# A change to a kernel

A Trainium2 kernel in raw Bass. Each change is traced through the code before it is run; then its result is given, and at the end why.

## The inputs

From the reference program:

~~~python
D_MODEL = 1024
BATCH = 1
SEQ = 1024
DEPTH = 2
GRID_W = 64
CTX_LEN = 256
RET_HEADS = 8
RET_DK = 64
RET_DV = 64
QK_WIDTH = RET_HEADS * RET_DK
RET_WIDTH = RET_HEADS * RET_DV
CONV_CH = 512
CONV_WIDTH = 31
MIX_WIDTH = RET_WIDTH + CONV_CH
D_FF = 4 * D_MODEL
CHUNK = 128
ROPE_BASE = 10000.0
LN_EPS = 1e-5
DEEPNORM_ALPHA = (2 * DEPTH) ** 0.25
DEEPNORM_BETA = (8 * DEPTH) ** -0.25
Q_OFF = 0
K_OFF = Q_OFF + QK_WIDTH
V_OFF = K_OFF + QK_WIDTH
G_OFF = V_OFF + RET_WIDTH
A_OFF = G_OFF + RET_WIDTH
B_OFF = A_OFF + CONV_CH
IN_WIDTH = B_OFF + CONV_CH
kernel_name = 'hybrid_retention_conformer_dit'
_drawn_inputs = setup_inputs
def setup_inputs(seed: int = 0) -> dict:
    key = jax.random.key(seed)
    ks = jax.random.split(key, 22)
    f32 = jnp.float32
    def nrm(k, shape, s):
        return jax.random.normal(k, shape, f32) * s
    base_rate = jnp.log(-jnp.log1p(-(2.0 ** (-5.0 - jnp.arange(RET_HEADS, dtype=f32)))))
    v_scale = jnp.ones((IN_WIDTH,), f32).at[V_OFF:G_OFF].set(DEEPNORM_BETA)
    return {
        'x': nrm(ks[0], (BATCH, SEQ, D_MODEL), 1.0),
        'c': nrm(ks[1], (BATCH, D_MODEL), 1.0),
        'ctx': nrm(ks[2], (BATCH, CTX_LEN, D_MODEL), 1.0),
        'c_ctx': nrm(ks[3], (D_MODEL,), 1.0),
        'w_ada': nrm(ks[4], (DEPTH, D_MODEL, 6 * D_MODEL), 0.5 * D_MODEL ** -0.5),
        'b_ada': nrm(ks[5], (DEPTH, 6 * D_MODEL), 0.01),
        'w_in': nrm(ks[6], (DEPTH, D_MODEL, IN_WIDTH), D_MODEL ** -0.5) * v_scale,
        'ret_log_rate_fwd': base_rate + nrm(ks[7], (DEPTH, RET_HEADS), 0.1),
        'ret_log_rate_bwd': base_rate + nrm(ks[8], (DEPTH, RET_HEADS), 0.1),
        'ret_gn_w': 1.0 + nrm(ks[9], (DEPTH, RET_WIDTH), 0.02),
        'ret_gn_b': nrm(ks[10], (DEPTH, RET_WIDTH), 0.02),
        'conv_w': nrm(ks[11], (DEPTH, CONV_WIDTH, CONV_CH), CONV_WIDTH ** -0.5),
        'conv_b': nrm(ks[12], (DEPTH, CONV_CH), 0.02),
        'conv_ln_w': 1.0 + nrm(ks[13], (DEPTH, CONV_CH), 0.02),
        'conv_ln_b': nrm(ks[14], (DEPTH, CONV_CH), 0.02),
        'w_out': nrm(ks[15], (DEPTH, MIX_WIDTH, D_MODEL), DEEPNORM_BETA * MIX_WIDTH ** -0.5),
        'ln1_w': 1.0 + nrm(ks[16], (DEPTH, D_MODEL), 0.02),
        'ln1_b': nrm(ks[17], (DEPTH, D_MODEL), 0.02),
        'w_ff1': nrm(ks[18], (DEPTH, D_MODEL, D_FF), D_MODEL ** -0.5),
        'w_ff2': nrm(ks[19], (DEPTH, D_FF, D_MODEL), DEEPNORM_BETA * D_FF ** -0.5),
        'ln2_w': 1.0 + nrm(ks[20], (DEPTH, D_MODEL), 0.02),
        'ln2_b': nrm(ks[21], (DEPTH, D_MODEL), 0.02),
    }
def setup_inputs(seed=0):
    import zlib
    import numpy as np
    out = dict(_drawn_inputs(seed))
    spreads = {}
    factors = {'b_ada': 6.312,
     'ret_log_rate_fwd': 22.648,
     'ret_log_rate_bwd': 22.712,
     'ret_gn_w': 41.925,
     'ret_gn_b': 41.938,
     'conv_b': 8.0,
     'conv_ln_w': 34.129,
     'conv_ln_b': 34.402}
    for name, (base, spread) in spreads.items():
        noise = np.random.default_rng([zlib.crc32(name.encode()), seed]).standard_normal(out[name].shape)
        drawn = base * np.exp(spread * noise) if base else spread * noise
        out[name] = jnp.asarray(drawn.astype(out[name].dtype))
    for name, factor in factors.items():
        out[name] = (out[name] * factor).astype(out[name].dtype)
    return out
~~~

## The kernel

This version passes the check below. Parts that the changes do not touch are left out, as marked.

~~~python
from contextlib import ExitStack
import numpy as np
import concourse.bass as bass
from concourse import mybir
from concourse.alu_op_type import AluOpType as ALU
F32 = mybir.dt.float32
F32R = mybir.dt.float32r
ACT = mybir.ActivationFunctionType
AX = mybir.AxisListType
P = 128
D = 1024
KT = D // P
DEPTH = 2
CTX_TILES, LAT_TILES = 2, 8
NT = CTX_TILES + LAT_TILES
NTOK = NT * P
HEADS, DK = 8, 64
PAIRS = HEADS // 2
# ... lines 19 to 24 left out
EPS = 1e-5
# ... lines 26 to 31 left out
IN_UNITS, OUT_UNITS = 24, 8
# ... lines 33 to 40 left out
UNIT_OF = {group: sum(2 if kind == "AB" else 4 for kind, _ in GROUPS[:i]) for i, group in enumerate(GROUPS)}
# ... lines 42 to 48 left out
def mix_in_plan(layer):
# ... lines 50 to 60 left out
        return max(n for n, st in enumerate(steps) if st[:2] == (kind, group[1]))
# ... lines 62 to 68 left out
    rows = []
    while n < len(steps) or posts or len(valued) < PAIRS * len(tiles) or ada or rows:
# ... lines 71 to 87 left out
        else:
# ... lines 89 to 97 left out
            if ada and not evacs:
                plan.append(("ada", *ada[0]))
                g, half = ada.pop(0)
# ... lines 101 to 139 left out
def shape_constants():
# ... lines 141 to 143 left out
    cols = np.stack([-(i + 1), -(P - i), -(P - 1 - i), -i], axis=1)
# ... lines 145 to 149 left out
    one = np.ones((CTX_TILES * P, DK // 2), f)
    rope = np.stack([np.concatenate([one, cos]), np.concatenate([0 * one, sin])], axis=1)
    rope = rope.reshape(NT, P, 2, DK // 2).transpose(1, 0, 2, 3)
    const = np.concatenate([np.eye(P, dtype=f), -np.maximum(dist, 0), -np.maximum(-dist, 0), cols], axis=1)
    return {"const_cols": np.ascontiguousarray(const, dtype=f),
            "const_rope": np.ascontiguousarray(rope, dtype=f)}
def layer_counts(l):
    n = len(tiles_of(l))
    runs = len(chunks_of(l))
    conv_steps, q_tiles, ret_steps = 4 * runs, PAIRS * NT, PAIRS * n
    t_in, t_mlp = (1 + runs if l else runs) * KT, runs * KT
    hidden, shares = 2 * runs * NBLK, 2 * n * NBLK
# ... lines 162 to 175 stand in the diff
        rot_part=4 * q_tiles, rot_done=2 * q_tiles,
# ... lines 177 to 183 stand in the diff
    for name in "y_done y_read y_add".split():
        counts[name] = shares
    pairs = {"g_st": 8 * ret_steps, "o_st": 8 * ret_steps}
    pairs.update({name: 8 * n for name in "o_in g_in cv_in res_in".split()})
    return counts, pairs
def build(nc, x, c, ctx, c_ctx, w_ada, b_ada, w_in, rate_f, rate_b, gn_w, gn_b, conv_w, conv_b,
          cln_w, cln_b, w_out, ln1_w, ln1_b, w_ff1, w_ff2, ln2_w, ln2_b, const_cols, const_rope, out):
    es = ExitStack()
    with es:
        es.enter_context(nc.allow_non_contiguous_dma(reason="small per-channel columns"))
        def sb(name, shape, dt=F32):
            return es.enter_context(nc.sbuf_tensor(name, shape, dt))
        def sem(name):
            return es.enter_context(nc.semaphore(name))
        ada_d = nc.dram_tensor("ada_rows", (DEPTH, 2, 6 * D), F32, kind="Internal").ap()
        o_d = nc.dram_tensor("retention_rows", (DEPTH, NTOK, 512), F32, kind="Internal").ap()
# ... lines 200 to 205 left out
        x_hi, x_lo = x_hl[:, 0], x_hl[:, 1]
# ... lines 207 to 211 left out
        KEEP, Y_SIZE = 656, 6400
        WORK = KEEP + NT * D + Y_SIZE
        work = sb("work", [P, WORK])
# ... lines 215 to 227 left out
        keep = carver(0, KEEP)
        ident = keep(P)
        expo = keep(4)
        neg_half = keep(16)
        decay = keep(2, HEADS)
        q_dec = keep(HEADS, 2)
        k_dec = keep(HEADS, 2)
        k_dec_raw = keep(HEADS, 2)
        c_dec = keep(2, PAIRS)
        cw = keep(4, TAPS)
        cb = keep(4)
        modc = keep(4, 2, KT)
        bn = keep(2, 12)
        mv = keep(2, 2)
        rs = keep(2, 1)
# ... lines 243 to 249 stand in the diff
        m = carver(XA, WORK)
        v_sb = m(NT, P)
        qk_t = m(NT, 2, P)
        kv_u = m(NT, 2, DK)
        state = m(NT, 2, DK)
        u_t = m(2, UT)
        acc = m(NTOK)
        rope = m(NT, 2, DK // 2)
        masks = m(HEADS, P)
# ... lines 259 to 268 left out
        o_out = m(2, P)
        sig = m(512)
        dist = inter.rearrange("p (a b) -> p a b", b=P)
# ... lines 272 to 278 stand in the diff
        sq = y(512)
        z_t = y(512)
        ln1_rows = work[:, YA:YA + 2 * D].rearrange("p (a b) -> p a b", b=D)
        y = carver(YA, WORK)
        gate2 = y(2, D)
# ... lines 284 to 286 left out
        ln2_rows = work[:, YA + 2 * D:YA + 4 * D].rearrange("p (a b) -> p a b", b=D)
# ... lines 288 to 290 left out
        banks = [es.enter_context(nc.psum_tensor(f"bank{i}", [P, 512], F32)) for i in range(8)]
        ps_proj = banks[0:PROJ_BANKS]
# ... lines 293 to 302 left out
        dve_chain, out_st = sem("dve_chain"), sem("out_st")
        x_st = sem("x_st")
        counts, pairs = layer_counts(0)
        S = {name: sem(name) for name in counts}
# ... lines 307 to 314 left out
        BEFORE = [counted_before(l) for l in range(DEPTH)]
# ... lines 316 to 344 left out
        def fetch(act, parity, parts):
            for cols, src in parts:
                dst = raw[:, parity, cols]
                if len(src.shape) == 3:
                    dst = dst.rearrange("p (a b) -> p a b", b=src.shape[2])
# ... lines 350 to 358 left out
        def unit_released(eng, l, u):
            s0 = BEFORE[l]
            if u < IN_UNITS:
                kind, i = group = group_of_unit(u)
                part = u - UNIT_OF[group]
# ... lines 364 to 368 left out
            else:
                g, part = (u - IN_UNITS) // 4, u % 4
# ... lines 371 to 405 left out
        def project(pe, l, u0, t, out_ps, first_tile, last_tile, done, part=slice(0, 512)):
            cols = slice(t * P, (t + 1) * P)
# ... lines 408 to 431 left out
        def beside_ln1(l):
            T, k, turns = tiles_of(l), 0, []
# ... lines 434 to 464 left out
                eng.wait_ge(S["ln1_done"], BEFORE[l]["ln1_done"] + tiles_of(l).index(t_last) + 1)
# ... lines 466 to 477 left out
        def row_of(l, p, t):
            T = tiles_of(l)
            return p * len(T) + T.index(t)
        block = es.enter_context(nc.Block())
        @block.sync
        def _(sp):
# ... lines 484 to 491 left out
            def ada_stored(groups):
                for par in range(2):
                    sp.wait_ge(ada_st[par], 16 * (groups // 2))
            def modulation(l, which, done):
                for i, sec in enumerate((0, 1, 3, 4)[2 * which:2 * which + 2]):
                    for cd in range(2):
                        sp.dma_start(modc[:, 2 * which + i, cd, :], ada_d[l, cd, sec * D:(sec + 1) * D].rearrange("(k p) -> p k", p=P)).then_inc(done, 16)
            def small_loads(l):
                for d, rate in enumerate((rate_f, rate_b)):
# ... lines 501 to 506 stand in the diff
                if g >= ADA_BUFS:
                    sp.wait_ge(ada_row, g - ADA_BUFS + 1)
                ada_load(sp, g)
                ada_bias_load(sp, g)
                if g == ADA_BUFS:
                    sp.dma_start(X[:, 0:CTX_TILES, :], ctx.rearrange("a (t p) d -> p (a t) d", p=P)).then_inc(S["x_in"], 16)
                    sp.dma_start(X[:, CTX_TILES:, :], x.rearrange("a (t p) d -> p (a t) d", p=P)).then_inc(S["x_in"], 16)
# ... lines 514 to 518 left out
            for l in range(DEPTH):
                s0, T = BEFORE[l], tiles_of(l)
                n = len(T)
                if l == 0:
                    small_loads(l)
                else:
                    for i, (t0, nt) in enumerate(chunks_of(DEPTH - 1)):
                        ln_source_ready(sp, l, 0, t0 + nt - 1)
                        rows_at = slice((t0 - CTX_TILES) * P, (t0 - CTX_TILES + nt) * P)
                        sp.dma_start(x_d[rows_at, :].rearrange("(t p) d -> p t d", p=P), X[:, t0:t0 + nt, :]).then_inc(x_st, 16)
                sp.wait_ge(S["split_in"], s0["split_in"] + N_IN0)
                if l:
# ... lines 531 to 536 stand in the diff
                for a in plan:
                    if a[0] == "evac" and steps[a[1]][0] == "Q":
                        _, p, t = steps[a[1]]
                        if has_query(l, t):
                            sp.wait_ge(S["evac_q"], s0["evac_q"] + queries_before(l, q) + 1)
                            sp.dma_start(g_d[l, t * P:(t + 1) * P, p * P:(p + 1) * P], g_out[:, q % 2, :]).then_inc(S["g_st"][q % 2], 16)
                        q += 1
# ... lines 544 to 551 stand in the diff
                            sp.wait_ge(S["conv_op"], s0["conv_op"] + (ct + 1) * TAPS * R)
                            c0 = conv_ranges(l)[0][0]
# ... lines 554 to 559 stand in the diff
                    sp.wait_ge(S["g_st"][par], s0["g_st"] + 16 * (n * PAIRS // 2))
                    sp.wait_ge(S["o_st"][par], s0["o_st"] + 16 * (n * PAIRS // 2))
                sp.wait_ge(S["cv_st"], s0["cv_st"] + 64)
                def residual(j):
                    t = T[j]
                    sp.wait_ge(S["mixtr_done"], s0["mixtr_done"] + j + 1)
# ... lines 566 to 569 left out
                    elif t < CTX_TILES:
# ... lines 571 to 573 left out
                    sp.dma_start(X[:, t, :], src).then_inc(S["res_in"][j % 2], 16)
                for j in range(n):
                    t = T[j]
                    if j >= 2:
                        sp.wait_ge(S["mix_a"], s0["mix_a"] + j - 1)
                        sp.wait_ge(S["cvt_done"], s0["cvt_done"] + j - 1)
                    sp.dma_start(X[:, t, 0:512], o_d[l, t * P:(t + 1) * P, :]).then_inc(S["o_in"][j % 2], 16)
                    sp.dma_start(g_in[:, j % 2, :], g_d[l, t * P:(t + 1) * P, :]).then_inc(S["g_in"][j % 2], 16)
                    sp.dma_start(cv_in[:, j % 2, :, :], cv_d[l, :, :, t * P:(t + 1) * P].rearrange("c p n -> p c n")).then_inc(S["cv_in"][j % 2], 16)
                    if j == 3:
                        for g in range(ada_all - ADA_LATE, ada_all):
# ... lines 585 to 591 stand in the diff
                        modulation(l, 1, S["mod2_in"])
                    if j >= 2:
                        residual(j - 2)
                residual(n - 2)
                residual(n - 1)
                for cd in range(2):
                    sp.dma_start(g_in[:, cd, :], ada_d[l, cd, 2 * D + 512:3 * D].partition_broadcast(P)).then_inc(S["gate_in"], 16)
                for i, r in enumerate((ln1_w, ln1_b)):
                    sp.dma_start(ln1_rows[:, i, :], r[l].partition_broadcast(P)).then_inc(S["gate_in"], 16)
                sp.wait_ge(S["ln1_done"], s0["ln1_done"] + n)
                for cd in range(2):
                    sp.dma_start(gate2[:, cd, :], ada_d[l, cd, 5 * D:6 * D].partition_broadcast(P)).then_inc(S["gate2_in"], 16)
                sp.wait_ge(S["h_split"], s0["h_split"] + 2 * len(chunks_of(l)) * NBLK)
                for i, r in enumerate((ln2_w, ln2_b)):
                    sp.dma_start(ln2_rows[:, i, :], r[l].partition_broadcast(P)).then_inc(S["gate2_in"], 16)
                if l + 1 < DEPTH:
                    small_loads(l + 1)
                if l == DEPTH - 1:
                    for j, t in enumerate(T):
                        sp.wait_ge(S["ln2_done"], s0["ln2_done"] + j + 1)
                        sp.dma_start(out[0, (t - CTX_TILES) * P:(t - CTX_TILES + 1) * P, :], X[:, t, :]).then_inc(out_st, 16)
            sp.wait_ge(out_st, 16 * LAT_TILES)
        @block.tensor
        def _(pe):
# ... lines 616 to 631 left out
            for l in range(DEPTH):
                s0, T = BEFORE[l], tiles_of(l)
# ... lines 634 to 636 left out
                def project_step(i):
# ... lines 638 to 645 left out
                    s, cols = slot_of(u), slice(t0 * P, (t0 + nt) * P)
# ... lines 647 to 667 left out
                for a in plan:
# ... lines 669 to 699 left out
                        nc.tensor.matmul(ps_sc[:, 0:2 * P], qk_t[:, t, 1, :], q_diag[:, r % 2, :], start=True, stop=True).then_inc(S["score_done"], 1)
# ... lines 701 to 709 left out
                        nc.tensor.matmul(ps_o[:, P:3 * P], qk_t[:, t, 0, :], s_diag[:, r % 2, :], start=True, stop=True).then_inc(S["val_done"], 1)
                    elif a[0] == "ada":
                        _, g, half = a
# ... lines 713 to 717 left out
                for st in range(n + 3):
                    if st < n:
# ... lines 720 to 722 left out
                        elif st == 0:
                            pe.wait_ge(S["post_evac"], s0["post_evac"] + n * PAIRS)
                            pe.wait_ge(S["u_evac"], s0["u_evac"] + NT * PAIRS)
                            pe.wait_ge(S["prob_done"], s0["prob_done"] + n * PAIRS)
                            pe.wait_ge(S["comb_b"], s0["comb_b"] + n * PAIRS)
# ... lines 728 to 730 left out
                        mm.then_inc(S["cvt_done"], 1)
                        if st < ADA_LATE:
                            for half in range(2):
                                ada_products(pe, ADA_FIRST + ADA_TAIL * (l + 1) - ADA_LATE + st, half)
                    j = st - 3
                    if j >= 0:
                        pe.wait_ge(S["mix_lo"], s0["mix_lo"] + j + 1)
                        if j >= 2:
                            pe.wait_ge(S["z_read"], s0["z_read"] + j - 1)
                        project(pe, l, IN_UNITS, T[j], ps_z[j % 2][:, :], j == 0, j == n - 1, S["z_done"])
# ... lines 741 to 747 stand in the diff
                            pe.wait_ge(ada_row, ADA_FIRST + ADA_TAIL * (l + 1) - ADA_LATE)
                        for k in range(KT):
                            mm = nc.tensor.transpose(ps_m[k // 4][:, (k % 4) * P:(k % 4 + 1) * P], X[:, T[j], k * P:(k + 1) * P], ident)
                        mm.then_inc(S["mixtr_done"], 1)
                for j, steps_now in enumerate(beside_ln1(l)):
                    if j < n:
                        pe.wait_ge(S["z_read"], s0["z_read"] + n + j - 1)
                        project(pe, l, IN_UNITS + 4, T[j], ps_z[j % 2][:, :], j == 0, j == n - 1, S["z_done"])
# ... lines 756 to 760 left out
                def hidden(b, ci, first):
                    t0, nt = chunks[ci]
                    for f in range(2):
# ... lines 764 to 768 left out
                        cols = slice(t0 * P, (t0 + nt) * P)
# ... lines 770 to 778 left out
                def share(b, first):
                    for ti, t in enumerate(T):
                        for half in range(2):
# ... lines 782 to 789 left out
                            for f in range(2):
                                wc = slice(half * 512, (half + 1) * 512)
                                cols = slice(t * P, (t + 1) * P)
# ... lines 793 to 806 left out
        def _(act):
# ... lines 808 to 816 left out
            def modulate_step(l, which, j):
# ... lines 818 to 823 left out
                nc.scalar.activation(mod32[:, j % 2, 0:n * P], tr_bank(which, j)[:, 0:n * P], ACT.Identity,
                                     bias=modc[:, 2 * which, cd, k:k + 1], scale=modc[:, 2 * which + 1, cd, k:k + 1]).then_inc(S["mod_in"], 1)
            for l in range(DEPTH):
                s0, T = BEFORE[l], tiles_of(l)
# ... lines 828 to 840 left out
                for a in plan:
                    if a[0] == "load":
                        load(l, a[1])
                    elif a[0] == "masks":
# ... lines 845 to 852 left out
                        for h in range(2):
                            rows64 = slice(h * DK, (h + 1) * DK)
                            last = nc.scalar.activation(c_dec[rows64, :, :], decay[rows64, :, h::2], ACT.Exp, scale=-float(P))
# ... lines 856 to 897 left out
                    elif a[0] == "post":
# ... lines 899 to 906 left out
                        for h in range(2):
                            r64 = slice(h * DK, (h + 1) * DK)
                            last = nc.scalar.activation(kv_u[r64, t, :, :], ps_u[r64, h * P:(h + 1) * P].rearrange("p (a b) -> p a b", b=DK), ACT.Copy)
                        last.then_inc(S["u_evac"], 1)
                    elif a[0] == "scores":
                        _, p, t = a
                        r = row_of(l, p, t)
                        if r >= 2:
                            act.wait_ge(S["score_done"], s0["score_done"] + r - 1)
                        act.wait_ge(S["post_evac"], s0["post_evac"] + r + 1)
                        for h in range(2):
                            r64 = slice(h * DK, (h + 1) * DK)
                            last = nc.scalar.activation(q_diag[r64, r % 2, h * P:(h + 1) * P], qk_t[r64, t, 0, :], ACT.Copy)
                        last.then_inc(S["qd_done"], 1)
                    elif a[0] == "values":
                        _, p, t = a
                        r = row_of(l, p, t)
                        act.wait_ge(S["scan_op"], s0["scan_op"] + 2 * NT * (p + 1))
                        if r >= 2:
                            act.wait_ge(S["val_done"], s0["val_done"] + r - 1)
                        for h in range(2):
# ... lines 928 to 954 stand in the diff
                load(l, IN_UNITS + 7)
                load(l, IN_UNITS + OUT_UNITS)
                load(l, IN_UNITS + OUT_UNITS + 1)
                act.wait_ge(S["one_added"], s0["one_added"] + 2)
                for turn, steps_now in enumerate(beside_ln1(l)):
# ... lines 960 to 1010 left out
        def _(pool):
            nc.gpsimd.memset(neg_half, -0.5).then_inc(half_set, 1)
            pool.wait_ge(half_set, 1)
            for l in range(DEPTH):
                s0, T = BEFORE[l], tiles_of(l)
# ... lines 1016 to 1024 left out
                for a in plan:
                    if a[0] == "load":
                        split_low(pool, l, a[1])
                    elif a[0] == "evac" and steps[a[1]][0] == "Q":
# ... lines 1029 to 1036 left out
                        dst = qk_rot[:, q % 2, :].rearrange("p (h f e) -> p h f e", h=4, e=2)
                        tmp = rot_tmp.rearrange("p (h f e) -> p h f e", h=4, e=2)
                        if not has_query(l, t):
                            src, dst, tmp = (piece[:, 2:] for piece in (src, dst, tmp))
                        half = [P, 4 if has_query(l, t) else 2, DK // 2]
# ... lines 1042 to 1045 left out
                        for e in range(2):
                            nc.gpsimd.tensor_tensor(dst[:, :, :, e], src[:, :, :, e], cos, ALU.mult).then_inc(S["rot_part"], 1)
                            nc.gpsimd.tensor_tensor(tmp[:, :, :, e], src[:, :, :, 1 - e], sin, ALU.mult).then_inc(S["rot_part"], 1)
                        pool.wait_ge(S["rot_part"], s0["rot_part"] + 4 * (q + 1))
                        nc.gpsimd.tensor_tensor(dst[:, :, :, 0], dst[:, :, :, 0], tmp[:, :, :, 0], ALU.subtract).then_inc(S["rot_done"], 1)
                        nc.gpsimd.tensor_tensor(dst[:, :, :, 1], dst[:, :, :, 1], tmp[:, :, :, 1], ALU.add).then_inc(S["rot_done"], 1)
# ... lines 1052 to 1054 left out
                        kd = k_dec_raw if (l == DEPTH - 1 and t < CTX_TILES) else k_dec
                        by_head = [P, 2, 2, DK]
                        nc.gpsimd.tensor_tensor(v_dec.rearrange("p (h d e) -> p h d e", h=2, d=2),
# ... lines 1058 to 1073 stand in the diff
                        pool.wait_ge(S["gn_aff"], s0["gn_aff"] + 2 * st + 2)
                        pool.wait_ge(S["silu_g"], s0["silu_g"] + st + 1)
                        nc.gpsimd.tensor_tensor(o, o, g_in[:, st % 2, :], ALU.mult).then_inc(S["mix_a"], 1)
# ... lines 1077 to 1080 left out
                def layer_norm_part(ln, done, ln_rows):
                    for st in range(n + 2):
                        if st < n:
# ... lines 1084 to 1086 left out
                            nc.gpsimd.tensor_tensor(rs[:, st % 2, :], mv[:, st % 2, 1:2], neg_half[:, 0:1], ALU.pow).then_inc(S[ln + "_pow"], 1)
# ... lines 1088 to 1112 left out
        def _(dve):
            chained = [0]
            def link(ins):
                chained[0] += 1
                ins.then_inc(dve_chain, 1)
                dve.wait_ge(dve_chain, chained[0])
# ... lines 1119 to 1125 left out
            def split_step(l, which, j):
                s0, base = BEFORE[l], N_IN0 * which
                t0, n, k = in_chunks(l, which)[j]
                cols = slice(t0 * P, (t0 + n) * P)
# ... lines 1130 to 1141 left out
            def ln_shift(l, j, ln):
                dve.wait_ge(S[ln + "_pow"], BEFORE[l][ln + "_pow"] + j + 1)
                nc.vector.scalar_tensor_tensor(shift[:, j % 2, :], mv[:, j % 2, 0:1], -1.0, rs[:, j % 2, :], ALU.mult, ALU.mult).then_inc(S[ln + "_shift"], 1)
            def ln_weight(l, j, ln, ln_rows):
                if by_vector(ln, j):
                    dve.wait_ge(S[ln + "_act"], BEFORE[l][ln + "_act"] + j + 1)
                    xt = X[:, tiles_of(l)[j], :]
                    nc.vector.tensor_tensor(xt, xt, ln_rows[:, 0, :], ALU.mult).then_inc(S[ln + "_x"], 1)
            for l in range(DEPTH):
                s0, T = BEFORE[l], tiles_of(l)
                n = len(T)
                dve.wait_ge(S["small_in"], s0["small_in"] + 96)
                nc.vector.tensor_scalar(modc[:, 1, :, :], modc[:, 1, :, :], 1.0, None, ALU.add).then_inc(S["one_added"], 1)
# ... lines 1155 to 1160 left out
                nc.vector.memset(u_t[:, :, mid:mid + 2 * REACH], 0.0)
                link(nc.vector.memset(u_t[:, :, UT - REACH:UT], 0.0))
                steps, plan = PLANS[l]
# ... lines 1164 to 1169 stand in the diff
                    if a[0] == "evac" and steps[a[1]][0] == "A":
                        i = a[1]
                        _, ct, r = steps[i]
# ... lines 1173 to 1178 left out
                        nc.vector.tensor_tensor(u_t[:, ct % 2, at:at + nt * P], ps_proj[i % PROJ_BANKS][:, 0:nt * P], sig[:, 0:nt * P], ALU.mult).then_inc(S["glu_done"], 1)
                    elif a[0] == "ada_row":
                        ada_bias(a[1])
                    elif a[0] == "masks":
                        dve.wait_ge(S["rope_in"], s0["rope_in"] + 32)
# ... lines 1184 to 1186 left out
                        for h in range(HEADS):
                            link(nc.vector.tensor_scalar(masks[:, h, :], dist[:, 1, :], decay[:, 1, h:h + 1], None, ALU.mult))
                            last = nc.vector.scalar_tensor_tensor(masks[:, h, :], dist[:, 0, :], decay[:, 0, h:h + 1], masks[:, h, :], ALU.mult, ALU.add)
# ... lines 1190 to 1207 left out
                    elif a[0] == "scores":
# ... lines 1209 to 1213 left out
                        nc.vector.tensor_tensor(probs[:, r % 2, :], ps_sc[:, 0:2 * P], masks[:, 2 * p:2 * p + 2, :].rearrange("p a b -> p (a b)"), ALU.mult).then_inc(S["prob_done"], 1)
                    elif a[0] == "values":
                        _, p, t = a
                        r = row_of(l, p, t)
                        dve.wait_ge(S["val_done"], s0["val_done"] + r + 1)
                        if r:
                            dve.wait_ge(S["comb_done"], s0["comb_done"] + r)
                        by_dir = inter.rearrange("p (h d e) -> p h d e", h=2, d=2)
                        nc.vector.tensor_tensor(inter.rearrange("p (a e) -> p a e", e=DK), ps_o[:, P:3 * P].rearrange("p (a e) -> p a e", e=DK),
                                                q_dec[:, 2 * p:2 * p + 2, :].rearrange("p a b -> p (a b)").unsqueeze(2).to_broadcast([P, 4, DK]), ALU.mult).then_inc(S["comb_a"], 1)
                        dve.wait_ge(S["comb_a"], s0["comb_a"] + r + 1)
                        nc.vector.tensor_tensor(by_dir[:, :, 0, :], ps_o[:, 0:P].rearrange("p (h e) -> p h e", h=2),
                                                by_dir[:, :, 0, :], ALU.add).then_inc(S["comb_b"], 1)
                        dve.wait_ge(S["comb_b"], s0["comb_b"] + r + 1)
                        if r >= 2:
# ... lines 1229 to 1239 stand in the diff
                            (tap, r), before = chain[i], s0["conv_op"] + ct * TAPS * R + i
                            if i == 2 * TAPS - 2 and ct:
                                dve.wait_ge(S["cv_st"], s0["cv_st"] + 16 * ct)
# ... lines 1243 to 1246 left out
                            if tap == 0:
                                if ct or i > 1:
                                    dve.wait_ge(S["conv_op"], before - (i == 1))
                                nc.vector.tensor_scalar(acc_ps, taps_in, wcol, cb[:, ct:ct + 1], ALU.mult, ALU.add).then_inc(S["conv_op"], 1)
                            else:
# ... lines 1252 to 1284 stand in the diff
                    if j >= 0:
                        dve.wait_ge(S["z_done"], s0["z_done"] + j + 1)
                        dve.wait_ge(S["res_in"][j % 2], s0["res_in"] + 16 * (j // 2 + 1))
                        nc.vector.tensor_tensor(z_t, banks[2 + j % 2][:, :], gate_row[:, cond_of(T[j]), :], ALU.mult).then_inc(S["z_read"], 1)
                        dve.wait_ge(S["z_read"], s0["z_read"] + j + 1)
                        link(nc.vector.scalar_tensor_tensor(X[:, T[j], 0:512], X[:, T[j], 0:512], ALPHA, z_t, ALU.mult, ALU.add))
                    j = st - 1
# ... lines 1292 to 1299 stand in the diff
                dve.wait_ge(S["mod2_in"], s0["mod2_in"] + 64)
                nc.vector.tensor_scalar(modc[:, 3, :, :], modc[:, 3, :, :], 1.0, None, ALU.add).then_inc(S["one_added"], 1)
                for st, steps_now in enumerate(beside_ln1(l)):
                    if st < n:
                        dve.wait_ge(S["z_done"], s0["z_done"] + n + st + 1)
                        nc.vector.tensor_tensor(z_t, banks[2 + st % 2][:, :], g_in[:, cond_of(T[st]), :], ALU.mult).then_inc(S["z_read"], 1)
                        dve.wait_ge(S["z_read"], s0["z_read"] + n + st + 1)
                        link(nc.vector.scalar_tensor_tensor(X[:, T[st], 512:D], X[:, T[st], 512:D], ALPHA, z_t, ALU.mult, ALU.add))
                        row_stats(st % 2, T[st], S["ln_var"])
                    if 1 <= st <= n:
                        ln_shift(l, st - 1, "ln")
# ... lines 1311 to 1316 left out
                def hidden(b, j, first):
                    t0, nt = chunks[j // 2]
                    cols = slice(t0 * P, (t0 + nt) * P)
# ... lines 1320 to 1387 left out
~~~

## The check

Each version is built for the chip and then run in the instruction-level simulator with its race detector on. The run must end, and the outputs must be finite and agree with the reference within bounds. A version can fail by a data race, a semaphore race, a deadlock, NaN or inf, wrong values, a read of memory that it has not written, or a refusal by the build. The simulator fills memory that was never written with NaN and refuses most reads of bytes that still belong to an earlier tile.

## Change 1, to the kernel above

~~~diff
--- before.py
+++ after.py
@@ -162,14 +162,14 @@
     each = {
         1: "kdec_done mask_arg mask_exp zero_set",
         2: "dec_op one_added",
-        n: "scaled cvt_done cnorm cn_var cn_pow conv_aff gn_cent gn_var gn_pow gn_norm mix_a mix_b mixtr_done "
-           "cn_shift mix_hi mix_lo silu_g sq_done ln_var ln_pow ln_shift ln_act ln1_done ln2_var ln2_pow ln2_shift "
+        n: "scaled cvt_done cnorm cn_var cn_pow mix_a mixtr_done "
+           "cn_shift mix_act mix_hi mix_lo silu_g ln_var ln_pow ln_shift ln_act ln1_done ln2_var ln2_pow ln2_shift "
            "ln2_act ln2_done",
         n // 2: "ln_x ln_own ln2_x ln2_own",
     }
     counts = {name: k for k, names in each.items() for name in names.split()}
     counts.update(
-        x_in=0 if l else 32, small_in=96, mod2_in=64, conv_in=80, rope_in=32, rows_in=96, gate_in=64, gate2_in=64, cv_st=64,
+        x_in=0 if l else 32, small_in=96, mod2_in=64, conv_in=112, rope_in=32, rows_in=64, gate_in=64, gate2_in=64, cv_st=64,
         tr_in=t_in + t_mlp, hi_in=t_in + t_mlp, mod_in=t_in + t_mlp, split_in=t_in + t_mlp, gn_aff=2 * n,
         proj_done=2 * conv_steps + q_tiles, post_evac=ret_steps,
         sig_done=conv_steps, glu_done=conv_steps, conv_op=4 * TAPS * runs, scan_op=2 * NT * PAIRS,
@@ -177,7 +177,7 @@
         z_done=2 * n, z_read=2 * n)
     for name in "qk_ready v_ready vdec_done u_done u_evac".split():
         counts[name] = q_tiles
-    for name in "evac_q qd_done sd_done score_done prob_done val_done comb_a comb_b comb_done".split():
+    for name in "evac_q qd_done sd_done score_done prob_done val_done comb_a comb_b comb_done o_var o_pow o_norm".split():
         counts[name] = ret_steps
     for name in "h_done relu_done h_sq h_high h_split".split():
         counts[name] = hidden
@@ -243,7 +243,11 @@
         shift = keep(2, 1)
         cond = keep(KT, 2)
         cond_s = keep(KT, 2)
-        gstat = keep(2, 3 * HEADS)
+        ostat = keep(2, 12)
+        omv = keep(2, 2, 2)
+        ors = keep(2, 2)
+        clnw = keep(4)
+        clnb = keep(4)
         XA = KEEP
         YA = XA + NT * D
         X = work[:, XA:YA].rearrange("p (t d) -> p t d", d=D)
@@ -272,7 +276,8 @@
         ident_s = o_out[:, 0, :]
         mod32 = carver(YA + 4096, WORK)(2, 512)
         y = carver(YA, WORK)
-        rows = y(4, 512)
+        rows = y(2, 512)
+        conv_act = y(2, 512)
         gate_row = y(2, 512)
         g_in = y(2, 512)
         cv_in = y(2, 4, P)
@@ -501,6 +506,8 @@
                     sp.dma_start(decay[:, d, :], rate[l].partition_broadcast(P)).then_inc(S["small_in"], 16)
                 modulation(l, 0, S["small_in"])
                 sp.dma_start(cb, conv_b[l].rearrange("(k p) -> p k", p=P)).then_inc(S["conv_in"], 16)
+                sp.dma_start(clnw, cln_w[l].rearrange("(k p) -> p k", p=P)).then_inc(S["conv_in"], 16)
+                sp.dma_start(clnb, cln_b[l].rearrange("(k p) -> p k", p=P)).then_inc(S["conv_in"], 16)
                 for ct in range(4):
                     sp.dma_start(cw[:, ct, :], conv_w[l, :, ct * P:(ct + 1) * P].rearrange("w p -> p w")).then_inc(S["conv_in"], 16)
             for g in range(ADA_FIRST):
@@ -531,6 +538,9 @@
                     sp.wait_ge(x_st, 32)
                 sp.dma_start(dist, const_cols[:, P:3 * P].rearrange("p (a b) -> p a b", b=P)).then_inc(S["rope_in"], 16)
                 sp.dma_start(rope, const_rope).then_inc(S["rope_in"], 16)
+                def retention_store(r, p, t):
+                    sp.wait_ge(S["o_norm"], s0["o_norm"] + r + 1)
+                    sp.dma_start(o_d[l, t * P:(t + 1) * P, p * P:(p + 1) * P], o_out[:, r % 2, :]).then_inc(S["o_st"][r % 2], 16)
                 steps, plan = PLANS[l]
                 q = 0
                 R = len(conv_ranges(l))
@@ -544,8 +554,9 @@
                     if a[0] == "values":
                         _, p, t = a
                         r = row_of(l, p, t)
-                        sp.wait_ge(S["comb_done"], s0["comb_done"] + r + 1)
-                        sp.dma_start(o_d[l, t * P:(t + 1) * P, p * P:(p + 1) * P], o_out[:, r % 2, :]).then_inc(S["o_st"][r % 2], 16)
+                        if r:
+                            retention_store(r - 1, *before)
+                        before = (p, t)
                     if a[0] == "taps":
                         _, ct, a0, a1 = a
                         if a1 == TAPS * R:
@@ -554,6 +565,7 @@
                             sp.dma_start(cv_d[l, ct, :, c0:], acc[:, c0:]).then_inc(S["cv_st"], 16)
                     if a[0] == "ada_row":
                         ada_store(a[1])
+                retention_store(n * PAIRS - 1, *before)
                 ada_all = ADA_FIRST + ADA_TAIL * (l + 1)
                 ada_stored(ada_all - ADA_LATE)
                 for par in range(2):
@@ -585,7 +597,7 @@
                             ada_store(g)
                         ada_stored(ada_all)
                     if j == 1:
-                        for i, r in enumerate((gn_w, gn_b, cln_w, cln_b)):
+                        for i, r in enumerate((gn_w, gn_b)):
                             sp.dma_start(rows[:, i, :], r[l].partition_broadcast(P)).then_inc(S["rows_in"], 16)
                         for cd in range(2):
                             sp.dma_start(gate_row[:, cd, :], ada_d[l, cd, 2 * D:2 * D + 512].partition_broadcast(P)).then_inc(S["rows_in"], 16)
@@ -741,7 +753,7 @@
                     j = st - 1
                     if 0 <= j < n:
                         pe.wait_ge(S["mix_a"], s0["mix_a"] + j + 1)
-                        pe.wait_ge(S["mix_b"], s0["mix_b"] + j + 1)
+                        pe.wait_ge(S["cnorm"], s0["cnorm"] + j + 1)
                         if j:
                             pe.wait_ge(S["mix_lo"], s0["mix_lo"] + j)
                         else:
@@ -928,27 +940,29 @@
                             r64 = slice(h * DK, (h + 1) * DK)
                             last = nc.scalar.activation(s_diag[r64, r % 2, h * P:(h + 1) * P].rearrange("p (a b) -> p a b", b=DK), state[r64, t, :, :], ACT.Copy)
                         last.then_inc(S["sd_done"], 1)
+                act.wait_ge(S["conv_in"], s0["conv_in"] + 112)
                 for st in range(n + 2):
                     if st < n:
                         act.wait_ge(S["g_in"][st % 2], s0["g_in"] + 16 * (st // 2 + 1))
                         nc.scalar.activation(g_in[:, st % 2, :], g_in[:, st % 2, :], ACT.Silu).then_inc(S["silu_g"], 1)
-                        act.wait_ge(S["gn_cent"], s0["gn_cent"] + st + 1)
-                        if st:
-                            act.wait_ge(S["gn_var"], s0["gn_var"] + st)
-                        nc.scalar.activation(sq, X[:, T[st], 0:512], ACT.Square).then_inc(S["sq_done"], 1)
+                    j = st - 1
+                    if 0 <= j < n:
+                        act.wait_ge(S["mixtr_done"], s0["mixtr_done"] + j + 1)
+                        if j >= 2:
+                            act.wait_ge(S["mix_lo"], s0["mix_lo"] + j - 1)
+                        for k in range(4):
+                            last = nc.scalar.activation(conv_act[:, j % 2, k * P:(k + 1) * P], banks[1][:, k * P:(k + 1) * P], ACT.Silu,
+                                                        bias=clnb[:, k:k + 1], scale=clnw[:, k:k + 1])
+                        last.then_inc(S["mix_act"], 1)
+                    if st < n:
                         act.wait_ge(S["cn_shift"], s0["cn_shift"] + st + 1)
                         nc.scalar.activation(X[:, T[st], 512:D], banks[4 + st % 2][:, :], ACT.Identity,
                                              bias=shift[:, st % 2, :], scale=rs[:, st % 2, :]).then_inc(S["cnorm"], 1)
-                    j = st - 1
                     if 0 <= j < n:
-                        act.wait_ge(S["mixtr_done"], s0["mixtr_done"] + j + 1)
-                        for half in range(2):
-                            dst = x_hi[:, 4 * half:4 * half + 4, T[j] * P:(T[j] + 1) * P]
-                            last = nc.scalar.activation(dst, banks[half][:, :].rearrange("p (a b) -> p a b", b=P), ACT.Copy)
-                        last.then_inc(S["mix_hi"], 1)
-                    if st < n:
-                        act.wait_ge(S["conv_aff"], s0["conv_aff"] + st + 1)
-                        nc.scalar.activation(X[:, T[st], 512:D], X[:, T[st], 512:D], ACT.Silu).then_inc(S["mix_b"], 1)
+                        cols = slice(T[j] * P, (T[j] + 1) * P)
+                        nc.scalar.activation(x_hi[:, 0:4, cols], banks[0][:, :].rearrange("p (a b) -> p a b", b=P), ACT.Copy)
+                        act.wait_ge(S["mix_act"], s0["mix_act"] + j + 1)
+                        nc.scalar.activation(x_hi[:, 4:8, cols], conv_act[:, j % 2, :].rearrange("p (a b) -> p a b", b=P), ACT.Copy).then_inc(S["mix_hi"], 1)
                     if st in (1, 2):
                         load(l, IN_UNITS + 3 + st)
                 load(l, IN_UNITS + 6)
@@ -1058,16 +1072,18 @@
                                                 v_sb[:, t, :].rearrange("p (h e) -> p h e", h=2).unsqueeze(2).to_broadcast(by_head),
                                                 kd[:, 2 * p:2 * p + 2, :].unsqueeze(3).to_broadcast(by_head), ALU.mult).then_inc(S["vdec_done"], 1)
                         q += 1
+                    elif a[0] == "values":
+                        r = row_of(l, *a[1:])
+                        pool.wait_ge(S["o_var"], s0["o_var"] + r + 1)
+                        nc.gpsimd.tensor_tensor(ors[:, r % 2, :], omv[:, r % 2, :, 1], neg_half[:, 0:2], ALU.pow).then_inc(S["o_pow"], 1)
                 for st in range(n + 1):
                     if st < n:
                         pool.wait_ge(S["cn_var"], s0["cn_var"] + st + 1)
                         nc.gpsimd.tensor_tensor(rs[:, st % 2, :], mv[:, st % 2, 1:2], neg_half[:, 0:1], ALU.pow).then_inc(S["cn_pow"], 1)
-                        pool.wait_ge(S["gn_var"], s0["gn_var"] + st + 1)
-                        nc.gpsimd.tensor_tensor(gstat[:, st % 2, 2 * HEADS:], gstat[:, st % 2, HEADS:2 * HEADS], neg_half[:, 0:HEADS], ALU.pow).then_inc(S["gn_pow"], 1)
                         o = X[:, T[st], 0:512]
                         if st == 0:
-                            pool.wait_ge(S["rows_in"], s0["rows_in"] + 96)
-                        pool.wait_ge(S["gn_norm"], s0["gn_norm"] + st + 1)
+                            pool.wait_ge(S["rows_in"], s0["rows_in"] + 64)
+                        pool.wait_ge(S["o_in"][st % 2], s0["o_in"] + 16 * (st // 2 + 1))
                         nc.gpsimd.tensor_tensor(o, o, rows[:, 0, :], ALU.mult).then_inc(S["gn_aff"], 1)
                         pool.wait_ge(S["gn_aff"], s0["gn_aff"] + 2 * st + 1)
                         nc.gpsimd.tensor_tensor(o, o, rows[:, 1, :], ALU.add).then_inc(S["gn_aff"], 1)
@@ -1164,6 +1180,12 @@
                 qn, bs, as_ = ([sum(st[0] == kind for st in steps[:i]) for i in range(len(steps) + 1)] for kind in "QBA")
                 runs = conv_ranges(l)
                 R = len(runs)
+                def head_norm(r):
+                    dve.wait_ge(S["o_pow"], s0["o_pow"] + r + 1)
+                    for h in range(2):
+                        part = o_out[:, r % 2, h * DK:(h + 1) * DK]
+                        last = nc.vector.tensor_scalar(part, part, omv[:, r % 2, h, 0:1], ors[:, r % 2, h:h + 1], ALU.subtract, ALU.mult)
+                    last.then_inc(S["o_norm"], 1)
                 F_ORDER = list(range(NT))
                 B_ORDER = [1, 0] + list(range(NT - 1, CTX_TILES - 1, -1))
                 for a in plan:
@@ -1229,11 +1251,25 @@
                             dve.wait_ge(S["o_st"][r % 2], s0["o_st"] + 16 * (r // 2))
                         nc.vector.tensor_tensor(o_out[:, r % 2, :].rearrange("p (h e) -> p h e", h=2), by_dir[:, :, 0, :],
                                                 by_dir[:, :, 1, :], ALU.add).then_inc(S["comb_done"], 1)
+                        if r:
+                            head_norm(r - 1)
+                        dve.wait_ge(S["comb_done"], s0["comb_done"] + r + 1)
+                        if r >= 2:
+                            dve.wait_ge(S["o_norm"], s0["o_norm"] + r - 1)
+                        for h in range(2):
+                            nc.vector.bn_stats(ostat[:, r % 2, 6 * h:6 * h + 6], o_out[:, r % 2, h * DK:(h + 1) * DK]).then_inc(dve_chain, 1)
+                        chained[0] += 2
+                        dve.wait_ge(dve_chain, chained[0])
+                        for h in range(2):
+                            nc.vector.bn_aggr(omv[:, r % 2, h, :], ostat[:, r % 2, 6 * h:6 * h + 6]).then_inc(dve_chain, 1)
+                        chained[0] += 2
+                        dve.wait_ge(dve_chain, chained[0])
+                        nc.vector.tensor_scalar(omv[:, r % 2, :, 1], omv[:, r % 2, :, 1], EPS, None, ALU.add).then_inc(S["o_var"], 1)
                     elif a[0] == "taps":
                         _, ct, a0, a1 = a
                         chain, lat = conv_chain(l), R - 2
                         if (ct, a0) == (0, 0):
-                            dve.wait_ge(S["conv_in"], s0["conv_in"] + 80)
+                            dve.wait_ge(S["conv_in"], s0["conv_in"] + 112)
                         if a0 == 0:
                             dve.wait_ge(S["glu_done"], s0["glu_done"] + (ct + 1) * R)
                         for i in range(a0, a1):
@@ -1252,33 +1288,18 @@
                                 dve.wait_ge(S["conv_op"], before - (1 if r >= lat else 0))
                                 into = acc[:, at:at + w] if tap == TAPS - 1 else acc_ps
                                 nc.vector.scalar_tensor_tensor(into, taps_in, wcol, acc_ps, ALU.mult, ALU.add).then_inc(S["conv_op"], 1)
+                head_norm(n * PAIRS - 1)
+                dve.wait_ge(S["rows_in"], s0["rows_in"] + 64)
                 for st in range(n + 3):
                     if st < n:
                         t, par = T[st], st % 2
                         ps = banks[4 + par]
-                        o = X[:, t, 0:512].rearrange("p (h e) -> p h e", h=HEADS)
-                        xc = X[:, t, 512:D]
-                        mean, var, rstd = (gstat[:, par, i * HEADS:(i + 1) * HEADS] for i in range(3))
                         dve.wait_ge(S["cvt_done"], s0["cvt_done"] + st + 1)
                         link(nc.vector.bn_stats(bn[:, par, 0:6], ps[:, :]))
                         link(nc.vector.bn_aggr(mv[:, par, :], bn[:, par, 0:6]))
                         nc.vector.tensor_scalar(mv[:, par, 1:2], mv[:, par, 1:2], EPS, None, ALU.add).then_inc(S["cn_var"], 1)
-                        dve.wait_ge(S["o_in"][par], s0["o_in"] + 16 * (st // 2 + 1))
-                        link(nc.vector.tensor_reduce(mean, o, AX.X, ALU.add))
-                        link(nc.vector.tensor_scalar(mean, mean, 1.0 / DK, None, ALU.mult))
-                        nc.vector.tensor_tensor(o, o, mean.unsqueeze(2).to_broadcast([P, HEADS, DK]), ALU.subtract).then_inc(S["gn_cent"], 1)
                         dve.wait_ge(S["cn_pow"], s0["cn_pow"] + st + 1)
                         nc.vector.scalar_tensor_tensor(shift[:, par, :], mv[:, par, 0:1], -1.0, rs[:, par, :], ALU.mult, ALU.mult).then_inc(S["cn_shift"], 1)
-                        dve.wait_ge(S["sq_done"], s0["sq_done"] + st + 1)
-                        link(nc.vector.tensor_reduce(var, sq.rearrange("p (h e) -> p h e", h=HEADS), AX.X, ALU.add))
-                        nc.vector.tensor_scalar(var, var, 1.0 / DK, EPS, ALU.mult, ALU.add).then_inc(S["gn_var"], 1)
-                        if st == 0:
-                            dve.wait_ge(S["rows_in"], s0["rows_in"] + 96)
-                        dve.wait_ge(S["cnorm"], s0["cnorm"] + st + 1)
-                        link(nc.vector.tensor_tensor(xc, xc, rows[:, 2, :], ALU.mult))
-                        nc.vector.tensor_tensor(xc, xc, rows[:, 3, :], ALU.add).then_inc(S["conv_aff"], 1)
-                        dve.wait_ge(S["gn_pow"], s0["gn_pow"] + st + 1)
-                        nc.vector.tensor_tensor(o, o, rstd.unsqueeze(2).to_broadcast([P, HEADS, DK]), ALU.mult).then_inc(S["gn_norm"], 1)
                     if 1 <= st <= ADA_LATE:
                         ada_bias(ADA_FIRST + ADA_TAIL * (l + 1) - ADA_LATE + st - 1)
                     j = st - 3
@@ -1292,8 +1313,8 @@
                     if 0 <= j < n:
                         dve.wait_ge(S["mix_hi"], s0["mix_hi"] + j + 1)
                         cols = slice(T[j] * P, (T[j] + 1) * P)
-                        for half in range(2):
-                            last = nc.vector.tensor_tensor(x_lo[:, 4 * half:4 * half + 4, cols], banks[half][:, :].rearrange("p (a b) -> p a b", b=P),
+                        for half, exact in enumerate((banks[0], conv_act[:, j % 2, :])):
+                            last = nc.vector.tensor_tensor(x_lo[:, 4 * half:4 * half + 4, cols], exact[:, :].rearrange("p (a b) -> p a b", b=P),
                                                            x_hi[:, 4 * half:4 * half + 4, cols].bitcast(F32), ALU.subtract)
                         last.then_inc(S["mix_lo"], 1)
                 dve.wait_ge(S["gate_in"], s0["gate_in"] + 64)
~~~

### Trace

1. Hunks in order.
- Counts: names such as mix_b, gn_cent, gn_var, gn_pow, gn_norm, conv_aff and sq_done go. mix_act, o_var, o_pow and o_norm come. conv_in becomes 112 and rows_in 64.
- Keep carver: gstat (48 words) becomes ostat, omv, ors, clnw and clnb.
- Y carver: `rows = y(4, 512)` becomes `rows = y(2, 512)` and `conv_act = y(2, 512)`.
- SP: two more small loads, the retention store delayed by one row, and two row loads fewer.
- PE: mix_b becomes cnorm.
- ACT: affine and SiLU move after the transpose, from banks[1] into conv_act.
- Pool: o_pow per retention row. The mix loop waits on o_in directly.
- DVE: head_norm and statistics per retention row. The group norm leaves the mix loop. mix_lo reads conv_act.

2. Space. 2·12 + 2·2·2 + 2·2 + 4 + 4 = 44 words replace 48, so KEEP = 656 shrinks in use. In Y, 2·512 + 2·512 equals the old 4·512, so gate_row, g_in and the rest keep their addresses. Four semaphores come and seven go.

3. conv_in. One cb, one clnw, one clnb and four cw loads make 7 × 16 = 112. ACT waits 112 before its mix loop and DVE waits 112 before its taps. `small_loads(l + 1)` is issued after the h_split wait, long after ACT's reads of clnw and clnb. rows_in counts two gn rows and two gate rows, 4 × 16 = 64. Both counts agree.

4. Retention rows, r = 0. DVE writes o_out[:, 0], waits comb_done 1, and runs two bn_stats and two bn_aggr. Each pair is followed by a dve_chain wait, then EPS and o_var = 1. Pool waits o_var 1 and writes ors[:, 0] with o_pow = 1.
At r = 1, after comb_done, `head_norm(0)` waits o_pow 1 and normalises o_out[:, 0] with o_norm = 1. SP at values 1 calls `retention_store(0, ...)`, which waits o_norm 1. At r = 2 the comb writes o_out[:, 0] after o_st[0] ≥ 16, which is store 0.
Is omv[:, 0] rewritten too early? `dve.wait_ge(S["o_norm"], s0["o_norm"] + r - 1)` asks for 1 there, which is head_norm(0). A middle row, r = 7, asks for 6 and covers head_norm(5). The last row is finished by `head_norm(n * PAIRS - 1)` and `retention_store(n * PAIRS - 1, *before)`, before the o_st totals are awaited.

5. Can the new chain deadlock? DVE at values r needs Pool to have passed values r−1 in the same plan. Pool there needs o_var from DVE at r−1. SP at r needs o_norm r, given by DVE at r, and DVE at r needs store r−2, which SP issued at r−1. Every edge points backwards or within one row, so the printed lines hold no cycle.

6. Arithmetic. Channel 512 + k·128 + p lands on partition p of block k after the transpose. `bias=clnb[:, k:k + 1], scale=clnw[:, k:k + 1]` come from "(k p) -> p k", so the affine is per partition as ACTIVATE wants: func(scale·in + bias). The mean and variance per 64-wide head match the removed group norm. The operands are legal: ACT reads PSUM, Pool touches SBUF only, and the second lo subtraction has both inputs in SBUF from partition 0.

7. The mix loop. ACT at st = 1 waits mixtr_done 1 (tile 0), writes conv_act[:, 0], then runs cnorm for tile 1, then the hi copies, the second one after mix_act 1. DVE waits mix_hi 1 and gives mix_lo 1. PE's transposes for tile 1 wait mix_lo 1, so banks 0 and 1 are free by then.
conv_act[:, 0] is rewritten for tile 2 after mix_lo ≥ 1, which is tile 0's read. No wait of ACT's depends on its own later work: tile st−1's transposes need cnorm st−1, silu_g st−1 and mix_lo st−2, all from earlier trips.

8. The removed DVE wait on cnorm also kept shift[:, par] alive. At st = 2 DVE rewrites shift[:, 0], which cnorm 0 reads. Before that, DVE at st = 1 waited mix_hi 1, which follows mixtr_done 1, which follows PE's wait cnorm ≥ 1. The rewrite is ordered. Pool's rewrite of rs[:, 0] waits on cn_var 3, later still.

9. Who else uses conv_act's bytes? `ln1_rows = work[:, YA:YA + 2 * D]` covers words YA to YA + 2047. rows is YA to YA + 1023. conv_act is YA + 1024 to YA + 2047, which is exactly ln1_rows[:, 1, :].
Before the change those words held the conv norm rows. DVE read them last before conv_aff, which led to mix_b and so to the transposes, so mixtr_done covered the read. Now they are written and read after mixtr_done.

10. SP's tail is `residual(n - 2)`, `residual(n - 1)`, two gate loads into g_in, then `sp.dma_start(ln1_rows[:, i, :], ...)`. The last printed compute wait on that path is `sp.wait_ge(S["mixtr_done"], s0["mixtr_done"] + j + 1)` with j = n − 1.
For layer 0, n = 10, so mixtr_done = 10 releases SP. The same value releases ACT at st = 10, whose j = 9 writes conv_act[:, 1] (words YA + 1536 to YA + 2047) from banks[1]. ACT then reads it into x_hi, and DVE reads it again for mix_lo 10. SP meanwhile sends ln1_b over words YA + 1024 to YA + 2047.

11. Is there any order between them? The DMA waits on neither mix_act, mix_hi nor mix_lo in the printed lines. ACT and DVE wait on nothing that holds them ahead of that load. The lines between the wait and the DMA in `residual` (566-569, 571-573) are left out; the visible `elif` and `src` suggest source selection, but they are not seen. Tile 8's mix_lo 9 precedes the transposes of tile 9, so only conv_act[:, 1] is exposed in layer 0. For layer 1, n = 8 and j = 7 expose the same half. The Trainium skill's architecture page says the engines run in parallel and meet only through semaphores, so SP's place in its own program gives no order against ACT.

12. What the values would do. If the DMA lands between ACT's write and DVE's subtraction, x_lo is ln1_b minus x_hi. If ACT writes last, ln1_b holds activations. Either is a consequence of the unordered accesses and depends on timing.

13. Weighing. The counts, the space, the retention pipeline and the deadlock question close. The fault is ln1_rows[:, 1, :] loaded over conv_act with only mixtr_done before it. It exists on every schedule as an unordered pair, while wrong values are only possible. The forecast is that the race detector reports a data race in work near the end of layer 0's mix phase. The remaining doubt is a hidden wait inside `residual`.

Verdict before the run: it fails with a data race (chance of passing: 5 in 100).

### Result

The version failed with a data race.

~~~text
RaceCondition: Single-core race (core 0)
WRITE(work) without proper synchronization with prior op WRITE(work) which is Activation instruction #609, but this WRITE is only synchronized with Activation instructions through #608. The current op is SDMA packets on HWDGE queue of SP (qSPDynamicHW) engines 0,1,2,3,4,5,6,7,8,9,10,11,12,13,14,15 (#198 on engine 0).
Prior Instruction I-9169 : ACT Activation wait:S[mix_lo]>=8 out=[dt.float32@work_set+12432:[[17296, 128], [1, 128]]] in=[dt.float32@bank1_set:[[512, 128], [1, 128]], dt.float32@work_set+516:[[17296, 128], [1, 1]], dt.float32@work_set+512:[[17296, 128], [1, 1]], 0] func=ActivationFunctionType.Silu 
Current Instruction I-406 :  SP DMACopy out=[dt.float32@work_set+11920:[[17296, 128], [1, 1024]]] in=[dt.float32@in_ln1_b_set:[[0, 128], [1, 1024]]] queue=qSPDynamicHW mode=Copy oob_is_err=True cce_op=AluOpType.bypass single_packet=False ant_dge_precooked=True  update:S[gate_in]+=16
~~~

## Trying a fix

Steps 9 to 11 found this fault. With YA = 10896, the SP write at 11920 is `ln1_rows[:, 1, :]`. The ACT write at 12432, waiting `mix_lo` >= 8, is block 0 of `conv_act[:, 1]` for j = 9. SP needs the final `mix_lo`, which covers ACT's accesses and DVE's last read.

~~~diff
--- before.py
+++ after.py
@@ -609,4 +609,5 @@
                 for cd in range(2):
                     sp.dma_start(g_in[:, cd, :], ada_d[l, cd, 2 * D + 512:3 * D].partition_broadcast(P)).then_inc(S["gate_in"], 16)
+                sp.wait_ge(S["mix_lo"], s0["mix_lo"] + n)
                 for i, r in enumerate((ln1_w, ln1_b)):
                     sp.dma_start(ln1_rows[:, i, :], r[l].partition_broadcast(P)).then_inc(S["gate_in"], 16)
~~~

The final `mix_lo` follows DVE's subtraction, which follows `mix_hi` and `mix_act`, so both ln1 loads come after every use of `conv_act` in each layer. No count or space changes. All residual loads are issued before the wait, and DVE asks for `gate_in` only after its mix loop, so no cycle appears. Layer 1 increments `mix_lo` long after this wait. The remaining risk is a second overlap in later work that the first race hid. Chance of passing: 88 in 100.

The patched version passed the check.

The pass confirms that the added order closes the reported race and blocks nothing in the simulator; the patched version was not run on a chip. The patch cures the fault and keeps the whole change. It also holds the load of `ln1_rows[:, 0, :]`, which does not touch `conv_act` and does not need this wait.

## Why change 1 failed

The ordering rule, from the Trainium skill's architecture page, is that engines run in parallel and meet only through semaphores; a count that releases both SP and ACT orders neither against the other.

In the passing kernel those words held conv-norm rows, whose last read led through conv_aff, mix_b and PE's transposes to mixtr_done.

A chip could load ln1_b over the activations, or keep activations in place of ln1_b (not run; timing decides).

The trace in hindsight. The forecast was right. Steps 9 to 11 decided it and hold: the shared words, then one mixtr_done count releasing both SP and ACT. Recounted against the code, 44 words for 48, conv_in 112, rows_in 64, the mix_lo bounds and the retention waits also hold. The result settles the doubt in steps 11 and 13, which rested on left-out lines of `residual`: no wait there orders this pair. The reported ACT write lies in `conv_act[:, 1]`, the half that step 11 named. Step 8's "later still" does not hold against DVE's rewrite of `shift[:, 0]`: that rewrite waits for `cn_pow` 3, which follows Pool's rewrite of `rs[:, 0]`. The `rs` rewrite is ordered all the same, since `cn_var` 3 comes after DVE's wait for `mix_hi` 1. Step 12's corrupted values were not observed. No second fault showed once the race was closed, and the patched version keeps the rest of the change.

To carry over. When a change puts a new buffer in words that a later DMA or engine write overlays, list the new buffer's last accesses on each engine, and check that the later write is ordered after all of them; a wait that sufficed for the old occupant may fire before the new one is used.
